# PSUM bank schedule of the dense expert-down tiles around the late transposes of the second gathered token group

A Trainium2 kernel in raw Bass, reviewed for correctness before it was run.

## The reference

~~~python
import math
import jax, jax.numpy as jnp
from jax import lax
import numpy as np
D_MODEL = 1024
BATCH = 1
SEQ = 512
DEPTH = 2
HEAD_DIM = 64
EPS = 1e-6
NEG = -1e30
A_HEADS = 8
A_PATTERNS = ((128, 1), (512, 4), (2048, 16))
A_BLOCK = 128
B_HEADS = 4
B_VDIM = 2 * HEAD_DIM
Q_BLOCK = 128
ATT_IN = 3 * A_HEADS * HEAD_DIM + 2 * (2 * B_HEADS * HEAD_DIM) + B_HEADS * B_VDIM
ATT_OUT = A_HEADS * HEAD_DIM + B_HEADS * B_VDIM
C_CHUNK = 128
C_GROUPS = 8
C_WIDTH = 2 * D_MODEL
C_GROUP_DIM = C_WIDTH // C_GROUPS
PEER_HEADS = 8
PEER_NKEYS = 128
PEER_EXPERTS = PEER_NKEYS * PEER_NKEYS
PEER_TOPK = 16
PEER_DKEY = 256
PEER_TOKEN_BLOCK = 128
kernel_name = 'hybrid_dilated_diff_sgu_peer'
def rms_norm(x, g):
    xf = x.astype(jnp.float32)
    y = xf * lax.rsqrt(jnp.mean(xf * xf, axis=-1, keepdims=True) + EPS)
    return (y * g.astype(jnp.float32)).astype(x.dtype)
def dilated_branch(q, k, v, window, dilation):
    b, s, h, dh = q.shape
    L = s // dilation
    span = window // dilation
    nb = -(-L // A_BLOCK)
    Lp = nb * A_BLOCK
    def to_sub(t):
        t = t.reshape(b, L, dilation, h, dh).transpose(0, 2, 3, 1, 4)
        t = jnp.pad(t, ((0, 0), (0, 0), (0, 0), (0, Lp - L), (0, 0)))
        return t.reshape(b, dilation, h, nb, A_BLOCK, dh)
    def with_prev(t):
        prev = jnp.pad(t, ((0, 0), (0, 0), (0, 0), (1, 0), (0, 0), (0, 0)))[:, :, :, :-1]
        return jnp.concatenate([prev, t], axis=4)
    qb = to_sub(q)
    kw = with_prev(to_sub(k))
    vw = with_prev(to_sub(v))
    scores = jnp.einsum('brhnqd,brhnkd->brhnqk', qb, kw).astype(jnp.float32) * (dh ** -0.5)
    qi = jnp.arange(nb)[:, None, None] * A_BLOCK + jnp.arange(A_BLOCK)[None, :, None]
    ki = (jnp.arange(nb)[:, None, None] - 1) * A_BLOCK + jnp.arange(2 * A_BLOCK)[None, None, :]
    dist = qi - ki
    valid = (dist >= 0) & (dist <= span) & (ki >= 0)
    scores = jnp.where(valid, scores, NEG)
    m = jnp.max(scores, axis=-1, keepdims=True)
    p = jnp.exp(scores - m)
    den = jnp.sum(p, axis=-1, keepdims=True)
    out = jnp.einsum('brhnqk,brhnkd->brhnqd', p, vw.astype(jnp.float32)) / den
    lse = (m + jnp.log(den))[..., 0]
    out = out.reshape(b, dilation, h, Lp, dh)[:, :, :, :L].transpose(0, 3, 1, 2, 4).reshape(b, s, h, dh)
    lse = lse.reshape(b, dilation, h, Lp)[:, :, :, :L].transpose(0, 3, 1, 2).reshape(b, s, h)
    return out, lse
def diff_attention(q1, q2, k1, k2, v, lam):
    b, s, h, dh = q1.shape
    nq = s // Q_BLOCK
    scale = dh ** -0.5
    kpos = jnp.arange(s)
    vf = v.astype(jnp.float32)
    def blockify(t):
        return t.reshape(b, nq, Q_BLOCK, h, dh).transpose(1, 0, 2, 3, 4)
    def one_block(args):
        qb1, qb2, start = args
        qpos = start + jnp.arange(Q_BLOCK)
        mask = kpos[None, :] <= qpos[:, None]
        def probs(qb, kk):
            sc = jnp.einsum('bqhd,bkhd->bhqk', qb, kk).astype(jnp.float32) * scale
            return jax.nn.softmax(jnp.where(mask, sc, NEG), axis=-1)
        a = probs(qb1, k1) - lam * probs(qb2, k2)
        return jnp.einsum('bhqk,bkhe->bqhe', a, vf)
    starts = jnp.arange(nq) * Q_BLOCK
    out = lax.map(one_block, (blockify(q1), blockify(q2), starts))
    return out.transpose(1, 0, 2, 3, 4).reshape(b, s, h, 2 * dh)
def attention_layer(x, norm_g, w_in, a_q_gain, a_k_gain, b_q_gain, b_k_gain,
                    lam_q1, lam_k1, lam_q2, lam_k2, b_sub_gain, w_out, lambda_init):
    b, s, _ = x.shape
    proj = rms_norm(x, norm_g) @ w_in
    aw = A_HEADS * HEAD_DIM
    bw = 2 * B_HEADS * HEAD_DIM
    aq, ak, av, bq, bk, bv = jnp.split(proj, [aw, 2 * aw, 3 * aw, 3 * aw + bw, 3 * aw + 2 * bw], axis=-1)
    aq = rms_norm(aq.reshape(b, s, A_HEADS, HEAD_DIM), a_q_gain)
    ak = rms_norm(ak.reshape(b, s, A_HEADS, HEAD_DIM), a_k_gain)
    av = av.reshape(b, s, A_HEADS, HEAD_DIM)
    outs, lses = [], []
    for window, dilation in A_PATTERNS:
        o, l = dilated_branch(aq, ak, av, window, dilation)
        outs.append(o)
        lses.append(l)
    wts = jax.nn.softmax(jnp.stack(lses), axis=0)
    out_a = jnp.sum(wts[..., None] * jnp.stack(outs), axis=0)
    bq = rms_norm(bq.reshape(b, s, B_HEADS, 2, HEAD_DIM), b_q_gain)
    bk = rms_norm(bk.reshape(b, s, B_HEADS, 2, HEAD_DIM), b_k_gain)
    bv = bv.reshape(b, s, B_HEADS, B_VDIM)
    lam = (jnp.exp(jnp.sum((lam_q1 * lam_k1).astype(jnp.float32)))
           - jnp.exp(jnp.sum((lam_q2 * lam_k2).astype(jnp.float32))) + lambda_init)
    out_b = diff_attention(bq[..., 0, :], bq[..., 1, :], bk[..., 0, :], bk[..., 1, :], bv, lam)
    out_b = rms_norm(out_b, b_sub_gain) * (1.0 - lambda_init)
    mixed = jnp.concatenate([out_a.reshape(b, s, aw), out_b.reshape(b, s, B_HEADS * B_VDIM)], axis=-1)
    return x + mixed.astype(x.dtype) @ w_out
def sgu_layer(x, norm_g, w_in, v_gain, w_spatial, b_spatial, w_out):
    b, s, _ = x.shape
    nc = s // C_CHUNK
    z = jax.nn.gelu(rms_norm(x, norm_g) @ w_in)
    u, v = jnp.split(z, 2, axis=-1)
    v = rms_norm(v, v_gain).reshape(b, nc, C_CHUNK, C_GROUPS, C_GROUP_DIM)
    causal = jnp.tril(jnp.ones((C_CHUNK, C_CHUNK), dtype=bool))
    ws = jnp.where(causal, w_spatial, 0.0)
    gate = jnp.einsum('gts,bnsgc->bntgc', ws, v) + b_spatial.T[None, None, :, :, None]
    y = (u * gate.reshape(b, s, C_WIDTH)) @ w_out
    return x + y.astype(x.dtype)
def peer_layer(x, norm_g, w_query, sub_keys, expert_down, expert_up):
    b, s, d = x.shape
    hn = rms_norm(x, norm_g).reshape(b * s // PEER_TOKEN_BLOCK, PEER_TOKEN_BLOCK, d)
    def block(xb):
        q = (xb @ w_query).reshape(-1, PEER_HEADS, 2, PEER_DKEY // 2)
        sc = jnp.einsum('thpc,hpkc->thpk', q, sub_keys).astype(jnp.float32)
        s1, i1 = lax.top_k(sc[:, :, 0], PEER_TOPK)
        s2, i2 = lax.top_k(sc[:, :, 1], PEER_TOPK)
        cand = (s1[..., :, None] + s2[..., None, :]).reshape(-1, PEER_HEADS, PEER_TOPK * PEER_TOPK)
        top, ci = lax.top_k(cand, PEER_TOPK)
        e1 = jnp.take_along_axis(i1, ci // PEER_TOPK, axis=-1)
        e2 = jnp.take_along_axis(i2, ci % PEER_TOPK, axis=-1)
        idx = e1 * PEER_NKEYS + e2
        g = jax.nn.softmax(top, axis=-1)
        hid = jax.nn.gelu(jnp.einsum('td,thkd->thk', xb, expert_down[idx]).astype(jnp.float32))
        return jnp.einsum('thk,thkd->td', (g * hid).astype(xb.dtype), expert_up[idx])
    y = lax.map(block, hn).reshape(b, s, d)
    return x + y.astype(x.dtype)
def setup_inputs(seed: int = 0) -> dict:
    key = jax.random.key(seed)
    keys = list(jax.random.split(key, 32))
    ne = (DEPTH + 1) // 2
    no = DEPTH // 2
    def nrm(shape, scale):
        return jax.random.normal(keys.pop(), shape, jnp.float32) * scale
    def gain(shape):
        return 1.0 + nrm(shape, 0.02)
    return {
        'x': nrm((BATCH, SEQ, D_MODEL), 1.0),
        'attn_norm_g': gain((ne, D_MODEL)),
        'attn_w_in': nrm((ne, D_MODEL, ATT_IN), D_MODEL ** -0.5),
        'a_q_gain': gain((ne, HEAD_DIM)),
        'a_k_gain': gain((ne, HEAD_DIM)),
        'b_q_gain': gain((ne, 2, HEAD_DIM)),
        'b_k_gain': gain((ne, 2, HEAD_DIM)),
        'lam_q1': nrm((ne, HEAD_DIM), 0.1),
        'lam_k1': nrm((ne, HEAD_DIM), 0.1),
        'lam_q2': nrm((ne, HEAD_DIM), 0.1),
        'lam_k2': nrm((ne, HEAD_DIM), 0.1),
        'b_sub_gain': gain((ne, B_VDIM)),
        'attn_w_out': nrm((ne, ATT_OUT, D_MODEL), ATT_OUT ** -0.5),
        'sgu_norm_g': gain((no, D_MODEL)),
        'sgu_w_in': nrm((no, D_MODEL, 2 * C_WIDTH), D_MODEL ** -0.5),
        'sgu_v_gain': gain((no, C_WIDTH)),
        'sgu_w_spatial': nrm((no, C_GROUPS, C_CHUNK, C_CHUNK), 0.5 * C_CHUNK ** -0.5),
        'sgu_b_spatial': 1.0 + nrm((no, C_GROUPS, C_CHUNK), 0.1),
        'sgu_w_out': nrm((no, C_WIDTH, D_MODEL), C_WIDTH ** -0.5),
        'ffn_norm_g': gain((DEPTH, D_MODEL)),
        'peer_w_query': nrm((DEPTH, D_MODEL, PEER_HEADS * PEER_DKEY), D_MODEL ** -0.5),
        'peer_sub_keys': nrm((DEPTH, PEER_HEADS, 2, PEER_NKEYS, PEER_DKEY // 2), (PEER_DKEY // 2) ** -0.5),
        'peer_down': nrm((DEPTH, PEER_EXPERTS, D_MODEL), D_MODEL ** -0.5),
        'peer_up': nrm((DEPTH, PEER_EXPERTS, D_MODEL), PEER_HEADS ** -0.5),
    }
def reference(x, attn_norm_g, attn_w_in, a_q_gain, a_k_gain, b_q_gain, b_k_gain,
              lam_q1, lam_k1, lam_q2, lam_k2, b_sub_gain, attn_w_out,
              sgu_norm_g, sgu_w_in, sgu_v_gain, sgu_w_spatial, sgu_b_spatial, sgu_w_out,
              ffn_norm_g, peer_w_query, peer_sub_keys, peer_down, peer_up):
    for layer in range(DEPTH):
        i = layer // 2
        if layer % 2 == 0:
            lambda_init = 0.8 - 0.6 * math.exp(-0.3 * layer)
            x = attention_layer(x, attn_norm_g[i], attn_w_in[i], a_q_gain[i], a_k_gain[i],
                                b_q_gain[i], b_k_gain[i], lam_q1[i], lam_k1[i], lam_q2[i], lam_k2[i],
                                b_sub_gain[i], attn_w_out[i], lambda_init)
        else:
            x = sgu_layer(x, sgu_norm_g[i], sgu_w_in[i], sgu_v_gain[i], sgu_w_spatial[i],
                          sgu_b_spatial[i], sgu_w_out[i])
        x = peer_layer(x, ffn_norm_g[layer], peer_w_query[layer], peer_sub_keys[layer],
                       peer_down[layer], peer_up[layer])
    return x
_drawn_inputs = setup_inputs
def setup_inputs(seed=0):
    import zlib
    import numpy as np
    out = dict(_drawn_inputs(seed))
    spreads = {}
    factors = {'a_q_gain': 4.673, 'a_k_gain': 4.399, 'sgu_norm_g': 3.098, 'sgu_v_gain': 6.929}
    for name, (base, spread) in spreads.items():
        noise = np.random.default_rng([zlib.crc32(name.encode()), seed]).standard_normal(out[name].shape)
        drawn = base * np.exp(spread * noise) if base else spread * noise
        out[name] = __import__('jax').numpy.asarray(drawn.astype(out[name].dtype))
    for name, factor in factors.items():
        out[name] = (out[name] * factor).astype(out[name].dtype)
    return out
~~~

## The kernel before

This version failed with a data race:

~~~text
PsumBankConflict: PSUM bank conflict (core 0): Activation READ(banks) and the earlier PE WRITE(banks) both use PSUM bank 7, partitions 0-31, and nothing orders them: the earlier instruction is PE instruction #5027 and engine Activation is only synchronized with PE instructions through #5011. Two engines may not access one 2048-byte PSUM bank within the same 32-partition quadrant at the same time, reads included and whether or not their bytes overlap (here partitions 0-127 on PE and 0-127 on Activation): the bank is one single-ported RAM per partition and the hardware does not arbitrate. On trn2 the NEFF runs to completion and NRT reports TRAINIUM_NC_ERROR_TYPE_PSUM_COLLISION (NRT_EXEC_COMPLETED_WITH_ERR, code 1004), a colliding read can return corrupted data and a colliding Activation or DVE write is mostly dropped; measured for every pairing of a PE write, an Activation read or write and a DVE read or write in one block, clean across quadrants and across banks. Order the two with a semaphore wait, or put them on different banks. (neuron-cc's scheduler fences such pairs, in a pass concourse does not run; Tile serializes the accesses to each PSUM bank.)
Prior Instruction I-16471 :  PE Matmult out=[dt.float32@banks_set+3968:[[4096, 128], [1, 128]]] in=[dt.float32@constants_set:[[512, 128], [1, 128]], dt.float32@operand_lo_set+8064:[[8192, 128], [1, 128]]] start_tensor_calc=False stop_tensor_calc=True tile_size=(128, 128) tile_position=(0, 0)  update:S[peer_x_rows]++1
[cut]
~~~

Parts that the change does not touch are left out, as marked.

~~~python
from contextlib import ExitStack
import concourse.bass as bass
from concourse import mybir
F32 = mybir.dt.float32
F32R = mybir.dt.float32r
U32 = mybir.dt.uint32
BF16 = mybir.dt.bfloat16
ALU = mybir.AluOpType
ACT = mybir.ActivationFunctionType
AX = mybir.AxisListType
P = 128
T = 512
TT = T // P
D = 1024
DC = D // P
EPS = 1e-6
TILE = 1024
RING = 4
WRING = 3
AHEAD = 2
NORM_RING = 4
HEADS_A = 8
HEADS_B = 4
DH = 64
LAMBDA_INIT = 0.8 - 0.6
PH = 8
KEYS = 128
TOPK = 16
WIDE = 4
DEEP = TOPK // WIDE
CAND = WIDE * TOPK + (TOPK - WIDE) * DEEP
GROUP = 8
GROUPS = KEYS // GROUP
GBLOCK = 32
NEVER = -3.0e38
CH = 16
GRP = 8
ATT_QK, ATT_V, ATT_OUT = 16, 8, 8
PQ, PDOWN, PUP = 2 * PH, KEYS, KEYS
SGU_V, SGU_U, SGU_OUT = 16, 16, 16
N_ATT = 0
N_PEER = [ATT_QK + ATT_V + ATT_OUT, 0]
N_SGU = N_PEER[0] + PQ + PDOWN + PUP
N_PEER[1] = N_SGU + SGU_V + SGU_U + SGU_OUT
N_TILES = N_PEER[1] + PQ + PDOWN + PUP
G_ATT, G_FFN, G_SGU, G_V, G_QK, G_SUB = 0, 8, 24, 32, 48, 64
N_GAIN = 65
G = P
X = 32
D0 = G + X
TD = T - D0
UNITS = TD // 8
GATE_BLOCKS = TD // GBLOCK
DOWN_RING, UP_RING = 6, 7
GROUP_ORDER = [0, GROUPS - 1] + list(range(1, GROUPS - 1))
PARTS = 4
PART_BLOCKS = [0, 3, 6, 9, GATE_BLOCKS]
GATE_STORED = [16 * (GATE_BLOCKS // 2), 16 * (GATE_BLOCKS - GATE_BLOCKS // 2)]
# ... lines 59 to 64 left out
LO_ON_DVE = [on_dve(n) for n in range(N_TILES)]
LO_COUNT = [sum(1 for m in range(n + 1) if LO_ON_DVE[m] == LO_ON_DVE[n]) for n in range(N_TILES)]
def build(nc, weight_tiles, down0, down1, up0, up1, x_t, gains, key_t, masks, consts, lam_in, ws_t, b_sp, out_t):
    hid_dram = nc.dram_tensor("hid_scratch", [GROUPS, P, GROUP * TD], F32, kind="Internal").ap()
    gate_dram = nc.dram_tensor("gate_scratch", [GROUPS, P, GATE_BLOCKS, GROUP * GBLOCK], F32, kind="Internal").ap()
    down_rows, up_rows = [down0, down1], [up0, up1]
    with ExitStack() as ctx:
        def sb(name, shape, dt=F32):
            return ctx.enter_context(nc.sbuf_tensor(name, shape, dt))
        def sem(name):
            return ctx.enter_context(nc.semaphore(name))
# ... lines 76 to 90 left out
        ps = ctx.enter_context(nc.psum_tensor("banks", [P, 8, 512], F32))
# ... lines 92 to 103 left out
        NORM = {"squared": DC, "summed": DC - 2, "totalled": 1, "mean": 1, "root": 1, "inverse": 1, "scaled": DC, "hi": DC, "lo_even": DC // 2, "lo_odd": DC // 2, "spread": 1}
# ... lines 105 to 115 left out
        PEER = {"keys_loaded": 16, "q_copied": PQ, "scored": PQ, "score_copied": PQ, "top_shifted": 1, "top_exp": 1, "routed": 2,
# ... lines 117 to 142 left out
        WAS = [{k: layer * total for k, total in PEER.items()} for layer in range(2)]
# ... lines 144 to 174 left out
        def normed_step(pe, n, out, s):
# ... lines 176 to 184 left out
            last.then_inc(tiles_done, 1)
        def columns_step(pe, n, out, x_hi, x_lo, start=True, stop=True, ready=None):
            b = n % WRING
            wait_lo(pe, n)
# ... lines 189 to 217 left out
        def norm_hi(act, s):
            act.wait_ge(s.mean, s.was["mean"] + 1)
            act.activation(root, root, ACT.Sqrt).then_inc(s.root, 1)
            for c in range(DC):
                act.wait_ge(s.scaled, s.was["scaled"] + c + 1)
                act.copy(oph[:, 0, c, :], nrm[:, c % NORM_RING, :]).then_inc(s.hi, 1)
        def norm_sum(pool, s, c):
            pool.wait_ge(s.squared, s.was["squared"] + c + 1)
# ... lines 226 to 242 left out
        def norm_dve(dve, s, col):
# ... lines 244 to 248 left out
            def odd_lo(c):
                dve.wait_ge(s.hi, s.was["hi"] + c + 1)
                dve.tensor_tensor(opl[:, 0, c, :], nrm[:, c % NORM_RING, :], oph[:, 0, c, :].bitcast(F32), ALU.subtract).then_inc(s.lo_odd, 1)
            for c in range(DC):
                if c >= NORM_RING:
# ... lines 254 to 259 left out
        def norm_pool(pool, s):
            for c in range(0, DC, 2):
                pool.wait_ge(s.hi, s.was["hi"] + c + 1)
                pool.tensor_tensor(opl[:, 0, c, :], nrm[:, c % NORM_RING, :], oph[:, 0, c, :].bitcast(F32), ALU.subtract).then_inc(s.lo_even, 1)
        qk = arena[:, 0:8192].rearrange("p (s t) -> p s t", s=16)
        vn = arena[:, 8192:12288].rearrange("p (t v) -> p t v", t=TT)
# ... lines 266 to 281 left out
        N_UNITS, N_JOBS = len(units), len(jobs)
        N_PAIRS, PAIRS_A = N_UNITS // 2, HEADS_A // 2 * TT
        job_of = [j for j, job in enumerate(jobs) for _ in job[3]]
        V_BANKS = ((4, 6, 7, 0), (1, 2, 3, 5))
        MIXED = 8
        HALF = DC // 2
        QK_A = ATT_QK // 2
        T_V, T_QKB, T_OUT = QK_A, QK_A + ATT_V, ATT_QK + ATT_V
        GROUP_AT = [PAIRS_A + 5 + k for k in range(DC)]
        LAST = N_PAIRS + 7
# ... lines 292 to 318 left out
        def attention_act(act):
# ... lines 320 to 365 left out
            def mixed_hi(c):
                if c < 4:
                    act.wait_ge(s_pv_used, c + 1)
                else:
                    act.wait_ge(m_scaled, c - 3)
                act.copy(oph[:, 1, c, :], mixed(c)).then_inc(m_hi, 1)
            for p in range(LAST):
                if p < PAIRS_A and p % 2 == 0:
# ... lines 374 to 412 left out
        def attention_pool(pool):
# ... lines 414 to 418 left out
            def mixed_lo(c):
                pool.wait_ge(m_hi, c + 1)
                pool.tensor_tensor(opl[:, 1, c, :], mixed(c), oph[:, 1, c, :].bitcast(F32), ALU.subtract).then_inc(m_lo, 1)
            for n in range(T_QKB):
                ahead_lo(pool, N_ATT + n)
            for p in range(LAST):
                if p < PAIRS_A and p % 2 == 0:
                    ahead_lo(pool, N_ATT + T_QKB + p // 2)
                if p in GROUP_AT[::2]:
# ... lines 428 to 442 left out
        def attention_pe(pe):
# ... lines 444 to 453 left out
            for k in range(QK_A):
# ... lines 455 to 458 left out
                else:
                    columns_step(pe, N_ATT + k, ps[:, qk_bank(k), :], oph[:, 0], opl[:, 0])
                if k:
                    head_sums(k - 1)
# ... lines 463 to 470 left out
            def half_step(n, out, base, w0, chunks, start, stop):
                b = n % WRING
                for i in range(HALF):
                    w = w0 + i * P
                    w_hi, w_lo = wh[:, b, w:w + P], wl[:, b, w:w + P]
                    x_hi, x_lo = oph[:, base, chunks + i, :], opl[:, base, chunks + i, :]
                    if base == 1:
                        pe.wait_ge(m_lo, chunks + i + 1)
                    pe.matmul(out, w_hi, x_hi, start=start and i == 0, stop=False)
                    pe.matmul(out, w_hi, x_lo, start=False, stop=False)
                    last = pe.matmul(out, w_lo, x_hi, start=False, stop=stop and i == HALF - 1)
                return last
            def qk_half(k, half):
# ... lines 484 to 518 left out
            def scores(p):
                for u in (2 * p, 2 * p + 1):
# ... lines 521 to 523 left out
                    else:
                        pe.wait_ge(s_masked, u - 1)
                    if kind == "B" and qt == 0:
                        pe.wait_ge(a_qk, QK_A + 2 * h + 2)
                for u in (2 * p, 2 * p + 1):
# ... lines 529 to 561 left out
            for p in range(LAST):
# ... lines 563 to 571 left out
                if p + 1 < N_PAIRS:
                    scores(p + 1)
                if 2 <= p <= PAIRS_A and p % 2 == 0:
                    pair_sums(QK_A + p // 2 - 1)
                for b in range(2):
# ... lines 577 to 606 left out
        def attention_dve(dve):
# ... lines 608 to 687 left out
            for p in range(LAST):
# ... lines 689 to 697 left out
                if p in GROUP_AT:
                    add_group(GROUP_AT.index(p), 6)
                if p < PAIRS_A and p % 2 == 1:
                    take_raw(QK_A + p // 2)
                for b in range(2):
# ... lines 703 to 721 left out
            for k in range(DC):
                add_group(DC + k, k % 4)
        hbuf = arena[:, 0:GROUP * TD].rearrange("p (s t) -> p s t", s=GROUP)
        cand = arena[:, 6144:6144 + PH * CAND].rearrange("p (h c) -> p h c", h=PH)
        cand_wide = cand[:, :, 0:WIDE * TOPK].rearrange("p h (a b) -> p h a b", a=WIDE)
# ... lines 727 to 754 left out
        x_down_f, x_down = side[:, 1152:1184], side[:, 1184:1216].bitcast(U32)
        x_gate_t, x_gate = side[:, 1216:1248], side[:, 1248:1280]
        hid_x, w_x, w_xt = side[:, 1280:1312], side[:, 1312:1344], side[:, 1344:1376]
        columns_t = side[:, 0:3 * TD].rearrange("p (q t) -> p q t", q=3)
        zeroed = side[:, 0:1088].rearrange("p (b z) -> p b z", b=2)
        oph_flat, opl_flat = (a.rearrange("p b c t -> p (b c t)") for a in (oph, opl))
        oh1 = oph_flat[:, 4096:6144].rearrange("p (b t i) -> p b t i", b=2, i=KEYS)
        eq2 = oph_flat[:, 6144:8192].rearrange("p (b t i) -> p b t i", b=2, i=KEYS)
        picked = arena[:, 6144:7168].bitcast(BF16).rearrange("p (h k a) -> p h k a", h=PH, k=TOPK)
        oh2 = arena[:, 6144:8192].rearrange("p (b t i) -> p b t i", b=2, i=KEYS)
        up_hi = [oph_flat[:, o:o + DC * TD].rearrange("p (c t) -> p c t", t=TD) for o in (4096, 0)]
        up_lo = [opl_flat[:, o:o + DC * TD].rearrange("p (c t) -> p c t", t=TD) for o in (4096, 0)]
        ring = [pair[:, :, :].rearrange("p b t -> p (b t)"), rows[:, 0, :], rows[:, 1, :]]
        ring += [arena[:, 2816:3840], arena[:, 3840:4864], arena[:, 4864:5888], arena[:, 15360:16384]]
        x_row = arena[:, 14336:15360].rearrange("p (d t) -> p d t", d=2)
        x_copies = [opl_flat[:, o:o + DC * P].rearrange("p (c t) -> p c t", c=DC) for o in (6144, 7168)]
        x_second = ps[:, 4:8:3, :]
        x_rows = ps[:, 5:7, :].rearrange("p b t -> p (b t)")
        acc = ps[:, 5:7, :]
        iota8 = ps[:, 4, 0:KEYS][:, None, :].to_broadcast([P, 8, KEYS])
        def gate_ps(u):
            return ps[:, 2 + u % 2, :].rearrange("p (t j) -> p t j", j=KEYS)
        def of_tokens(q, t0):
            return columns_t[:, q, t0:t0 + 8][:, :, None].to_broadcast([P, 8, KEYS])
        hid_in = [arena[:, o:o + GROUP * TD].rearrange("p (j t) -> p j t", j=GROUP) for o in (0, 5888)]
        gate_in = arena[:, 8704:8704 + 2 * GROUP * TD].rearrange("p (b n j t) -> p b n j t", b=2, n=GATE_BLOCKS, j=GROUP)
        def loaded_by(layer, g):
            whole, first = 32 * PARTS, 16 * PARTS
            if g % 2 == 0:
                return (layer * GROUPS // 2 + g // 2 + 1) * whole
            return (layer * GROUPS // 2 + g // 2 + 1) * whole - (layer + 1) * (whole - first)
        UNIT_FROM = 73
        UNIT_TILE = [UNIT_FROM + u * 7 // 8 for u in range(UNITS)]
        TURN_TILE = UNIT_FROM - 3
        ROUTE_DOTS, UNIT_DOTS, TAIL_DOTS = 54, 64, 10
        QUADS, QUADS_X = G // 4, X // 4
        DENSE = (0, 1, 7)
        QUAD_TILE = [13 + q * 12 // 5 for q in range(QUADS)] + [93 + q * 13 // 5 for q in range(QUADS_X)]
        X_TILE = [PDOWN + k * 11 // 4 for k in range(X)]
        X_FIRST = PDOWN - 6
        GATHER_X_AT = [PDOWN - 3] + [X_TILE[k] + 1 for k in range(X - 1)]
        W_TILE = 3
        def units_at(h):
            return [u for u in range(UNITS) if UNIT_TILE[u] == h]
        def quads_at(v):
            return [q for q in range(QUADS + QUADS_X) if QUAD_TILE[q] == v]
        def row_token(j):
            if j >= G:
                return X // 4 * (j % 4) + (j - G) // 4
            return G // 4 * (j % 4) + j // 4
        def dot_tile(k):
            if k < ROUTE_DOTS:
                return 15 + k * (TURN_TILE - 16) // ROUTE_DOTS
            k -= ROUTE_DOTS
            if k < UNIT_DOTS:
                return UNIT_TILE[k * UNITS // UNIT_DOTS]
            k -= UNIT_DOTS
            return UNIT_TILE[-1] + 1 + k
        def after_dot(k):
            return dot_tile(k) + (3 if k < ROUTE_DOTS else 1)
        GATHER_DOWN_AT = [13 + k // 2 if k < DOWN_RING else after_dot(k - DOWN_RING) for k in range(P)]
        UP_ORDER = [6] + [(P - DOWN_RING + i) % DOWN_RING for i in range(DOWN_RING)]
        GATHER_UP_AT = [PDOWN - 4] + [dot_tile(P - DOWN_RING + i) + 1 for i in range(DOWN_RING)]
        GATHER_UP_AT += [PDOWN + QUAD_TILE[(j - UP_RING) // 4] + 1 + (j - UP_RING) % 4 // 2 for j in range(UP_RING, D0)]
        DOWN_COUNT = [-(-(P - b) // DOWN_RING) for b in range(DOWN_RING)]
        UP_COUNT = [-(-(D0 - b) // UP_RING) for b in range(UP_RING)]
        def peer_sp(sp, layer):
            s, was, n0 = peer, WAS[layer], N_PEER[layer]
            ready, value = (att_added, 2 * DC) if layer == 0 else (g_added, DC)
            for m in range(PQ):
                load_tile(sp, n0 + m)
                if m == 3:
                    sp.wait_ge(ready, value)
                    sp.dma_start(keys, key_t[layer]).then_inc(s.keys_loaded, 16)
            def store_hid(q):
                sp.wait_ge(s.gelu_done, was["gelu_done"] + 4 * q + 4)
                sp.dma_start(hid_dram[q // 2, :, q % 2 * 4 * TD:(q % 2 + 1) * 4 * TD],
                             hbuf[:, q % 2 * 4:q % 2 * 4 + 4, :]).then_inc(s.hid_stored[q % 2], 16)
            def store_gates(n):
                sp.wait_ge(s.gate_copied, was["gate_copied"] + 8 * n + 8)
                dst = gate_dram[:, :, n, :].rearrange("g p r -> p g r")
                sp.dma_start(dst, gstage[:, 1 - n % 2, :, :].rearrange("p (g j) t -> p g (j t)", g=GROUPS)).then_inc(s.gate_stored[1 - n % 2], 16)
            def load_hid(g, part):
# ... lines 838 to 841 left out
                sp.dma_start(hid_in[b][:, w * part:w * part + w, :].rearrange("p j t -> p (j t)"),
                             hid_dram[GROUP_ORDER[g], :, w * TD * part:w * TD * (part + 1)]).then_inc(s.group_loaded[b], 16)
            def load_gate(g, part):
                b, n0, n1 = 1 - g % 2, PART_BLOCKS[part], PART_BLOCKS[part + 1]
                sp.dma_start(gate_in[:, b, n0:n1, :, :].rearrange("p n j t -> p (n j t)"),
                             gate_dram[GROUP_ORDER[g], :, n0:n1, :].rearrange("p n r -> p (n r)")).then_inc(s.group_loaded[b], 16)
            HID_AT = [UNIT_TILE[-1] + d for d in (8, 9, 10, 11)]
            GATE_AT = [UNIT_TILE[-1] + d for d in (10, 11, 12, 13)]
            gate_slots = {UNIT_TILE[4 * n + 3] + 7: n for n in range(GATE_BLOCKS)}
            for h in range(PDOWN):
                load_tile(sp, n0 + PQ + h)
                if h >= 11 and h % 4 == 3 and (h - 11) // 4 < 2 * (GROUPS - 1):
                    store_hid((h - 11) // 4)
                if h in gate_slots:
# ... lines 856 to 860 left out
                if h in GATE_AT:
                    if h == GATE_AT[0]:
                        sp.wait_ge(s.gate_stored[1], (layer + 1) * GATE_STORED[1])
                    load_gate(0, GATE_AT.index(h))
            u0 = n0 + PQ + PDOWN
            for k in range(RING):
                load_tile(sp, u0 + k)
                load_gate(1, k)
            for v in range(PUP):
                g, k = v // 8, v % 8
                if v + RING < PUP:
                    load_tile(sp, u0 + v + RING)
                if k == 2 and g + 2 < GROUPS:
                    sp.wait_ge(s.gated_lo, was["gated_lo"] + 8 * (g + 1))
                if 2 <= k < 2 + PARTS and g + 2 < GROUPS:
                    load_hid(g + 2, k - 2)
                if 3 <= k < 3 + PARTS and g + 2 < GROUPS:
                    load_gate(g + 2, k - 3)
        def peer_act(act, layer):
            s, was, n0 = peer, WAS[layer], N_PEER[layer]
            if layer == 0:
                act.wait_ge(att_added, 2 * DC)
# ... lines 883 to 885 left out
            norm_hi(act, pn[layer])
            for m in range(PQ):
                ahead_hi(act, n0 + m)
                act.wait_ge(tiles_done, n0 + m + 1)
                if m >= 2:
                    act.wait_ge(s.scored, was["scored"] + m - 1)
                act.copy(pair[:, m % 2, :], ps[:, m % 4, :]).then_inc(s.q_copied, 1)
            def gated_hi(g, j):
                if j == 0 and g >= 1:
                    act.wait_ge(tiles_done, n0 + PQ + PDOWN + 8 * (g - 1))
                act.wait_ge(s.gated, was["gated"] + 8 * g + j + 1)
                act.copy(up_hi[g % 2][:, j, :], hid_in[1 - g % 2][:, j, :]).then_inc(s.gated_hi, 1)
            def scale(u):
                act.wait_ge(s.equals, was["equals"] + u + 1)
                for t in range(8):
                    last = act.mul(oh2[:, u % 2, t, :], eq2[:, u % 2, t, :].bitcast(F32), columns_t[:, 2, 8 * u + t:8 * u + t + 1])
                last.then_inc(s.g_scaled, 1)
            def evacuate(u):
                for q in (2 * u, 2 * u + 1):
                    n = q // 8
                    act.wait_ge(s.gate_made, was["gate_made"] + q + 1)
                    if q % 8 == 0 and n >= 2:
                        act.wait_ge(s.gate_stored[1 - n % 2], layer * GATE_STORED[1 - n % 2] + 16 * (n // 2))
                    t0 = q % 8 * 4
                    act.copy(gstage[:, 1 - n % 2, :, t0:t0 + 4], gate_ps(q).rearrange("p t j -> p j t")).then_inc(s.gate_copied, 1)
            for h in range(PDOWN):
                ahead_hi(act, n0 + PQ + h)
                if h == 6:
                    act.wait_ge(pn[layer].lo_even, pn[layer].was["lo_even"] + DC // 2)
                    act.wait_ge(pn[layer].lo_odd, pn[layer].was["lo_odd"] + DC // 2)
                    for part, operand in enumerate((oph, opl)):
                        tokens = operand[:, 0, :, G:D0].bitcast(F32)[:, :, None, :].to_broadcast([P, DC, G // X, X])
                        act.copy(x_copies[part].rearrange("p c (r t) -> p c r t", r=G // X), tokens).then_inc(s.x_copied, 1)
                if h == TURN_TILE - 1:
                    act.wait_ge(s.top_shifted, was["top_shifted"] + 1)
                    act.activation(g_all, g_all, ACT.Exp).then_inc(s.top_exp, 1)
                if h == UNIT_FROM:
                    act.wait_ge(s.turn_copied, was["turn_copied"] + 1)
                for u in units_at(h):
                    scale(u)
                    if u:
                        evacuate(u - 1)
                if h == UNIT_TILE[-1] + 1:
                    evacuate(UNITS - 1)
                act.wait_ge(tiles_done, n0 + PQ + h + 1)
                if h >= 8 and h % 4 == 0:
                    act.wait_ge(s.hid_stored[h // 4 % 2], was["hid_stored"] + 16 * (h // 8))
                act.activation(hbuf[:, h % 8, :], ps[:, DENSE[h % 3], 0:TD], ACT.Gelu_apprx_tanh).then_inc(s.gelu_done, 1)
                if h >= PDOWN - 4:
                    for j in range(2 * (h - PDOWN + 4), 2 * (h - PDOWN + 4) + 2):
                        gated_hi(0, j)
            def place_w(c):
                if c < 2:
                    act.wait_ge(s.w_copied, was["w_copied"] + 1)
                else:
                    act.wait_ge(s.quads, was["quads"] + 4 * (c - 1))
                dst = zeroed[:, c % 2, 31:543].rearrange("p (g i r) -> p g i r", g=4, i=4)[:, :, :, 0]
                if c < QUADS // 4:
                    act.copy(dst, w_t.rearrange("p (g m) -> p g m", g=4)[:, :, 4 * c:4 * c + 4]).then_inc(s.z_ready, 1)
                else:
                    act.wait_ge(s.w_x, was["w_x"] + 1)
                    m0 = 4 * c - QUADS
                    act.copy(dst, w_xt.rearrange("p (g m) -> p g m", g=4)[:, :, m0:m0 + 4]).then_inc(s.z_ready, 1)
            for v in range(PUP):
                ahead_hi(act, n0 + PQ + PDOWN + v)
                if v == W_TILE:
                    act.wait_ge(s.dotted, was["dotted"] + P)
                    act.activation(hid_g, hid_g, ACT.Gelu_apprx_tanh).then_inc(s.hid_g, 1)
                if v == W_TILE + 4:
                    act.wait_ge(s.w_turned, was["w_turned"] + 1)
                    act.copy(w_t, ps[:, 5, 0:P]).then_inc(s.w_copied, 1)
                    act.wait_ge(s.z_cleared, was["z_cleared"] + 1)
                    place_w(0)
                    place_w(1)
                if v == X_TILE[-1] - PDOWN + 2:
                    act.wait_ge(s.x_dotted, was["x_dotted"] + X)
                    act.activation(hid_x, hid_x, ACT.Gelu_apprx_tanh).then_inc(s.hid_x, 1)
                for c in range(2, (QUADS + QUADS_X) // 4):
                    if v == QUAD_TILE[4 * c] - 2:
                        place_w(c)
                if v == QUAD_TILE[QUADS - 1] + 2:
                    act.wait_ge(s.quads, was["quads"] + QUADS)
                    act.copy(x_row, acc).then_inc(s.acc_copied, 1)
                if v == QUAD_TILE[-1] + 2:
# ... lines 970 to 972 left out
                if v // 8 + 1 < GROUPS:
                    gated_hi(v // 8 + 1, v % 8)
                elif layer == 0 and v % 8:
                    c = v % 8 - 1
                    if c % 4 == 0:
# ... lines 978 to 980 left out
        def peer_pool(pool, layer):
            s, was, n0 = peer, WAS[layer], N_PEER[layer]
            norm_pool(pool, pn[layer])
            for m in range(PQ):
                ahead_lo(pool, n0 + m)
            def gather_down(k):
                if k == 0:
# ... lines 988 to 1013 left out
            for h in range(PDOWN + PUP):
                ahead_lo(pool, n0 + PQ + h)
                for k in range(X):
                    if GATHER_X_AT[k] == h:
                        gather_second(k)
                for k in range(P):
                    if GATHER_DOWN_AT[k] == h:
                        gather_down(k)
                for j in range(D0):
                    if GATHER_UP_AT[j] == h:
                        gather_up(j)
                c = h - PDOWN - PUP + DC - 1
                if layer == 0 and c >= 1:
                    norm_sum(pool, sn, c)
        def peer_pe(pe, layer):
            s, was, n0 = peer, WAS[layer], N_PEER[layer]
            norm_total(pe, pn[layer])
            norm_spread(pe, pn[layer])
            def scores(hp):
# ... lines 1033 to 1037 left out
                                     start=True, stop=True)
                last.then_inc(s.scored, 1)
            for m in range(PQ):
                if m >= 4:
                    pe.wait_ge(s.q_copied, was["q_copied"] + m - 3)
                if m == 0:
                    normed_step(pe, n0, ps[:, 0, :], pn[layer])
                else:
                    columns_step(pe, n0 + m, ps[:, m % 4, :], oph[:, 0], opl[:, 0])
                if m == 1:
                    for c in range(DC):
                        out = x_rows[:, c * P:(c + 1) * P]
                        pe.matmul(out, oph[:, 0, c, 0:G].bitcast(F32), ident, start=True, stop=False)
                        pe.matmul(out, opl[:, 0, c, 0:G].bitcast(F32), ident, start=False, stop=True)
                    pe.wait_ge(s.keys_loaded, was["keys_loaded"] + 16)
                if m:
                    scores(m - 1)
            scores(PQ - 1)
            pe.wait_ge(s.q_copied, was["q_copied"] + PQ)
            def gates_of(u):
                pe.wait_ge(s.onehots, was["onehots"] + u + 1)
                pe.wait_ge(s.g_scaled, was["g_scaled"] + u + 1)
                for q in (2 * u, 2 * u + 1):
                    if q >= 2:
                        pe.wait_ge(s.gate_copied, was["gate_copied"] + q - 1)
                    out = gate_ps(q)
                    for t in range(4):
                        b, tk = u % 2, q % 2 * 4 + t
                        last = pe.matmul(out[:, t, :], oh1[:, b, tk, :].bitcast(F32), oh2[:, b, tk, :], start=t == 0, stop=True,
                                         skip_group_check=True)
                    last.then_inc(s.gate_made, 1)
            for h in range(PDOWN):
                if h == 2:
                    pe.wait_ge(s.score_copied, was["score_copied"] + 2 * PH)
                if h >= 3:
                    pe.wait_ge(s.gelu_done, was["gelu_done"] + h - 2)
                columns_step(pe, n0 + PQ + h, ps[:, DENSE[h % 3], 0:TD], oph[:, 0, :, D0:T], opl[:, 0, :, D0:T])
                if h == TURN_TILE:
                    pe.wait_ge(s.routed, was["routed"] + 2)
                    for q, src in enumerate((e1, e2, g_all.rearrange("p t h k -> p t (h k)"))):
                        for tt in range(1, TT):
                            pe.transpose(ps[:, 2 + q, (tt - 1) * P:tt * P], src[:, tt, :], ident)
                    pe.transpose(ps[:, 4, T - P:T], experts_f, ident).then_inc(s.turned, 1)
                for u in units_at(h):
                    gates_of(u)
                if h == X_FIRST:
                    pe.wait_ge(s.onehots, was["onehots"] + UNITS)
                    pe.wait_ge(s.x_copied, was["x_copied"] + 2)
                    for c in range(DC):
                        out = ps[:, (4, 7)[c // 4], c % 4 * P:(c % 4 + 1) * P]
                        pe.matmul(out, x_copies[0][:, c, :].bitcast(F32), ident, start=True, stop=False)
                        last = pe.matmul(out, x_copies[1][:, c, :].bitcast(F32), ident, start=False, stop=True)
                    last.then_inc(s.x_rows, 1)
            u0 = n0 + PQ + PDOWN
            pe.wait_ge(s.gelu_done, was["gelu_done"] + PDOWN)
            pe.wait_ge(s.gate_copied, was["gate_copied"] + 2 * UNITS)
            def rows_up(q):
                c, i = q // 4, q % 4
                pe.wait_ge(s.z_ready, was["z_ready"] + c + 1)
                for j in range(4 * q, 4 * q + 4):
                    pe.wait_ge(up_gathered[j % UP_RING], 16 * (layer * UP_COUNT[j % UP_RING] + j // UP_RING + 1))
                if q == 0:
                    pe.wait_ge(s.w_copied, was["w_copied"] + 1)
                if q == QUADS:
                    pe.wait_ge(s.acc_copied, was["acc_copied"] + 1)
                if q in (0, QUADS):
                    for d in range(2):
                        pe.matmul(acc[:, d, :], zeroed[:, 1, 0:1].to_broadcast([P, P]), ring[UP_ORDER[4 * q % UP_RING]][:, d * 512:(d + 1) * 512],
                                  start=True, stop=False, skip_group_check=True)
                for d in range(2):
                    for g in range(4):
                        z0 = 32 * (4 * g + i) + 31 - q % QUADS
                        last = pe.matmul(acc[32 * g:32 * g + 32, d, :], zeroed[:, c % 2, z0:z0 + 32],
# ... lines 1111 to 1113 left out
            for v in range(PUP):
                if v >= 4:
                    pe.wait_ge(s.added, was["added"] + v - 3)
                g = v // 8
                columns_step(pe, u0 + v, ps[:, v % 4, 0:TD], up_hi[g % 2], up_lo[g % 2],
                             ready=(lambda c, g=g: pe.wait_ge(s.gated_lo, was["gated_lo"] + 8 * g + c + 1)) if v % 8 == 0 else None)
                if v == W_TILE + 3:
# ... lines 1121 to 1135 left out
        def peer_dve(dve, layer):
            s, was, n0 = peer, WAS[layer], N_PEER[layer]
            norm_dve(dve, pn[layer], G_FFN + layer * DC)
            for hp in range(2 * PH):
# ... lines 1140 to 1254 left out
            for q in range(3):
                dve.tensor_copy(columns_t[:, q, :], ps[:, 2 + q, X:X + TD])
            dve.tensor_copy(x_gate_t, ps[:, 4, 0:X])
            link(dve.tensor_copy(x_down_f, ps[:, 3, 0:X]))
# ... lines 1259 to 1261 left out
            link(dve.tensor_copy(ps[:, 4, 0:KEYS], iota))
            for u in range(UNITS):
                if u >= 2:
                    dve.wait_ge(s.gate_made, was["gate_made"] + 2 * u - 2)
                dve.tensor_tensor(eq2[:, u % 2], iota8, of_tokens(1, 8 * u), ALU.is_equal).then_inc(s.equals, 1)
                dve.tensor_tensor(oh1[:, u % 2], iota8, of_tokens(0, 8 * u), ALU.is_equal).then_inc(s.onehots, 1)
                dot_until(ROUTE_DOTS + UNIT_DOTS * (u + 1) // UNITS)
            dot_until(P)
            dve.wait_ge(s.g_scaled, was["g_scaled"] + UNITS)
            dve.memset(side[:, 0:1088], 0.0).then_inc(s.z_cleared, 1)
            dve.transpose(x_gate, x_gate_t)
# ... lines 1273 to 1275 left out
            def gate_slice(g, j):
                b = 1 - g % 2
                dve.wait_ge(s.group_loaded[b], loaded_by(layer, g))
                if g == 1:
                    dve.wait_ge(s.gelu_done, was["gelu_done"] + PDOWN - GROUP + j + 1)
                dve.tensor_tensor(hid_in[b][:, j, :].rearrange("p (n t) -> p n t", n=GATE_BLOCKS),
                                  hid_in[b][:, j, :].rearrange("p (n t) -> p n t", n=GATE_BLOCKS), gate_in[:, b, :, j, :],
# ... lines 1283 to 1290 left out
            for j in range(GROUP):
                gated_lo(0, j)
            u0 = n0 + PQ + PDOWN
            for v in range(PUP):
                g, k = v // 8, v % 8
                if v + AHEAD < PUP and LO_ON_DVE[u0 + v + AHEAD]:
                    split_lo(dve, u0 + v + AHEAD, lo_dve)
                for x in range(X):
# ... lines 1299 to 1312 left out
                if v == QUAD_TILE[-1] + 5:
                    for half in range(2):
                        dve.wait_ge(s.acc_turned, was["acc_turned"] + 2 + half + 1)
                        columns = xt[:, 4 * half:4 * half + 4, G:D0].rearrange("p c (g m) -> p c g m", g=4)
                        sums = ps[:, (7, 4)[half], :].rearrange("p (c g m) -> p c g m", c=4, g=4)[:, :, :, 0:X // 4]
                        dve.tensor_tensor(columns, columns, sums, ALU.add).then_inc(s.rows_added, 1)
                if g + 1 < GROUPS:
                    gate_slice(g + 1, k)
                dve.wait_ge(tiles_done, u0 + v + 1)
                dve.tensor_tensor(xt[:, k, D0:T], xt[:, k, D0:T], ps[:, v % 4, 0:TD], ALU.add).then_inc(s.added, 1)
                if g + 1 < GROUPS:
                    gated_lo(g + 1, k)
# ... lines 1325 to 1328 left out
        GATE_LAG = 8
# ... lines 1330 to 1342 left out
        def sgu_act(act):
# ... lines 1344 to 1346 left out
            for s in range(SGU_V):
                ahead_hi(act, N_SGU + s)
                if s % 4 == 3:
                    b = s // 4
                    act.wait_ge(tiles_done, N_SGU + s + 1)
                    for tt in range(TT):
                        act.activation(sv[:, tt, b * 512:(b + 1) * 512], ps[:, b % 2 * 4 + tt, :], ACT.Gelu_apprx_tanh).then_inc(g_v, 1)
            def y_split(c):
                if c == DC:
                    act.wait_ge(tiles_done, N_SGU + SGU_V + SGU_U)
                act.wait_ge(g_y, c + 1)
                act.copy(oph[:, y_buf(c), c % DC, :], pair[:, c % 2, :]).then_inc(y_hi, 1)
            for s in range(SGU_U):
                ahead_hi(act, N_SGU + SGU_V + s)
                act.wait_ge(tiles_done, N_SGU + SGU_V + s + 1)
                act.activation(su[:, s, :], ps[:, s % 4, :], ACT.Gelu_apprx_tanh).then_inc(g_u, 1)
                if s == 4:
                    act.wait_ge(g_vs, 2)
# ... lines 1365 to 1379 left out
        def sgu_pool(pool):
# ... lines 1381 to 1384 left out
            def y_rest(c):
                pool.wait_ge(y_hi, c + 1)
                pool.tensor_tensor(opl[:, y_buf(c), c % DC, :], pair[:, c % 2, :], oph[:, y_buf(c), c % DC, :].bitcast(F32),
                                   ALU.subtract).then_inc(y_lo, 1)
            for s in range(SGU_V + SGU_U):
# ... lines 1390 to 1402 left out
        def sgu_pe(pe):
# ... lines 1404 to 1416 left out
            for s in range(SGU_V):
                if s < 4:
                    wait_norm_lo(pe, sn, 2 * s)
                    wait_norm_lo(pe, sn, 2 * s + 1)
                if s % 4 == 0 and s >= 8:
                    pe.wait_ge(g_v, (s // 4 - 1) * TT)
                rows_step(pe, N_SGU + s, range(s // 4 % 2 * 4, s // 4 % 2 * 4 + TT), s % 4)
            for s in range(SGU_U):
                if s == 0:
                    pe.wait_ge(g_v, 3 * TT)
                if s >= 4:
                    pe.wait_ge(g_u, s - 3)
                columns_step(pe, N_SGU + SGU_V + s, ps[:, s % 4, :], oph[:, 0], opl[:, 0])
                if s >= GATE_LAG:
                    gate(s - GATE_LAG)
            for s in range(SGU_OUT):
# ... lines 1433 to 1435 left out
                if s == 11:
                    pe.wait_ge(g_added, 1)
                columns_step(pe, N_SGU + SGU_V + SGU_U + s, ps[:, o % 7, :], oph[:, 1 - half], opl[:, 1 - half], start=half == 0, stop=half == 1,
                             ready=(lambda c, half=half: pe.wait_ge(y_lo, DC * half + c + 1)) if s in (0, 4) else None)
                if s < 4:
# ... lines 1441 to 1518 left out
def kernel(**inputs):
# ... lines 1520 to 1547 left out
    pairs = [np.tile(a["a_q_gain"][0], 2)] * 4 + [np.tile(a["a_k_gain"][0], 2)] * 4
# ... lines 1549 to 1559 left out
    consts = np.stack([eye, np.ones((128, 128)), np.kron(np.eye(2), np.ones((64, 64))), np.tile(np.arange(128), (128, 1))],
# ... lines 1561 to 1578 left out
    for name, v in arrays.items():
        arrays[name] = np.ascontiguousarray(v)
        args.append(nc.dram_tensor(name, v.shape, mb.dt.from_np(v.dtype), kind="ExternalInput").ap())
    args.append(nc.dram_tensor("out_t", (128, 8, 512), F32, kind="ExternalOutput").ap())
# ... lines 1583 to 1586 left out
~~~

## The change

The dense half of the PEER layer multiplies 128 expert-down tiles into three rotating PSUM banks, and ScalarE applies gelu out of them. Late in that loop TensorE lays out the rows of 32 further gathered tokens in banks 4 and 7, so the rotation should have left bank 7 by then. A function `dense(h)` replaces the fixed table: from `DENSE_TO` on, every third tile goes to bank 3, which the gate products no longer need. One added TensorE wait holds that switch until ScalarE has copied out all gate products.

~~~diff
--- before.py
+++ after.py
@@ -787,9 +787,11 @@
         UNIT_TILE = [UNIT_FROM + u * 7 // 8 for u in range(UNITS)]
         TURN_TILE = UNIT_FROM - 3
         ROUTE_DOTS, UNIT_DOTS, TAIL_DOTS = 54, 64, 10
         QUADS, QUADS_X = G // 4, X // 4
-        DENSE = (0, 1, 7)
+        DENSE_TO = UNIT_TILE[-1] + 5
+        def dense(h):
+            return 3 if h % 3 == 2 and h >= DENSE_TO else (0, 1, 7)[h % 3]
         QUAD_TILE = [13 + q * 12 // 5 for q in range(QUADS)] + [93 + q * 13 // 5 for q in range(QUADS_X)]
         X_TILE = [PDOWN + k * 11 // 4 for k in range(X)]
         X_FIRST = PDOWN - 6
         GATHER_X_AT = [PDOWN - 3] + [X_TILE[k] + 1 for k in range(X - 1)]
@@ -929,9 +931,9 @@
                     evacuate(UNITS - 1)
                 act.wait_ge(tiles_done, n0 + PQ + h + 1)
                 if h >= 8 and h % 4 == 0:
                     act.wait_ge(s.hid_stored[h // 4 % 2], was["hid_stored"] + 16 * (h // 8))
-                act.activation(hbuf[:, h % 8, :], ps[:, DENSE[h % 3], 0:TD], ACT.Gelu_apprx_tanh).then_inc(s.gelu_done, 1)
+                act.activation(hbuf[:, h % 8, :], ps[:, dense(h), 0:TD], ACT.Gelu_apprx_tanh).then_inc(s.gelu_done, 1)
                 if h >= PDOWN - 4:
                     for j in range(2 * (h - PDOWN + 4), 2 * (h - PDOWN + 4) + 2):
                         gated_hi(0, j)
             def place_w(c):
@@ -1070,9 +1072,11 @@
                 if h == 2:
                     pe.wait_ge(s.score_copied, was["score_copied"] + 2 * PH)
                 if h >= 3:
                     pe.wait_ge(s.gelu_done, was["gelu_done"] + h - 2)
-                columns_step(pe, n0 + PQ + h, ps[:, DENSE[h % 3], 0:TD], oph[:, 0, :, D0:T], opl[:, 0, :, D0:T])
+                if h == DENSE_TO:
+                    pe.wait_ge(s.gate_copied, was["gate_copied"] + 2 * UNITS)
+                columns_step(pe, n0 + PQ + h, ps[:, dense(h), 0:TD], oph[:, 0, :, D0:T], opl[:, 0, :, D0:T])
                 if h == TURN_TILE:
                     pe.wait_ge(s.routed, was["routed"] + 2)
                     for q, src in enumerate((e1, e2, g_all.rearrange("p t h k -> p t (h k)"))):
                         for tt in range(1, TT):
~~~

## The check

The check is the build for the chip, then a run in the instruction-level simulator with its race detector on. The run must end, and the outputs must be finite and agree with the reference within bounds. The ways it can end:

A. it passes
B. a data race: two accesses to the same memory (SBUF, PSUM or DRAM) that nothing orders, a PSUM bank conflict among them
C. a semaphore race: a wait that different increments can meet, or an increment or clear that is not ordered with a wait and can change what the wait sees
D. deadlock or hang: instructions wait on each other for ever, whether the build finds the cycle, the simulator stops, or the run times out
E. NaN or inf turns up in an output or on the way
F. wrong values: finite, but they differ from the reference by more than the check allows
G. a read of memory that was never written or still holds another tile's data, or an access out of bounds
H. the build refuses the kernel: no space, an operand or instruction that the hardware rules do not allow, or a check of the builder such as low-precision accumulation
I. the chip stops the program with an error

## The review, before the run

**Numbers.** `TD` = 512 − 160 = 352, `UNITS` = 44, and `UNIT_TILE[-1]` = 73 + 43·7//8 = 110. So `DENSE_TO` = 115 and `X_FIRST` = 122. Since 115 % 3 = 1, the last dense tile in bank 7 is h = 113. Tiles 116, 119, 122 and 125 use bank 3.

**Bank 7, the old conflict.** At h = 122 PE writes `ps[:, (4, 7)[c // 4], ...]` right after its columns step. Tile 122 formerly sat in bank 7 with its gelu still pending, and tile 125 would also have overwritten `x_second`. Now the last ScalarE read of bank 7 is gelu 113. Before tile 122 PE passes `pe.wait_ge(s.gelu_done, was["gelu_done"] + h - 2)`, which is 120 and covers gelu 0 to 119. Closed. No dense tile touches bank 7 afterwards.

**Bank 3, the new tenant.** Odd gate products use it through `gate_ps`.
- The last ones are written at h = 110, and ScalarE copies them in `evacuate(UNITS - 1)` at its h = 111.
- `gate_copied` rises once per q, 88 per layer. The new wait asks for `was["gate_copied"] + 2 * UNITS` at h = 115, before the first bank-3 tile.
- The earlier DVE reads of bank 3 (the `columns_t` and `x_down_f` copies) precede the one-hots that `gates_of` waited for.

**Rotation across the switch.** Tile h needs the gelu of h − 3 at most. Tile 119 waits for 117, which covers gelu 116 in bank 3. Tiles 122 and 125 follow the same rule. ScalarE and PE both call `dense(h)`, so the two sides agree.

**Deadlock at the new wait.** ScalarE at h = 111 needs `gate_made` 88, issued by PE at h = 110.
- `evacuate(40)`, at ScalarE h = 108, needs the store of block 8, at SP h = 110. That store needs `gate_copied` 72, reached at ScalarE h = 104.
- SP's `load_tile` for 110 reuses the slot of tile 106, which ScalarE splits at h = 104.
- The hid store that ScalarE h = 108 waits for is at SP h = 111 and needs tile 107, split at h = 105.
- Nothing in this chain waits for PE at 115 or later.

**Into the up loop.** `columns_step` there uses banks 0 to 3. PE first waits for `gelu_done` + `PDOWN` and for all `gate_copied`, so bank 3 is free at v = 3.

**Bank 4.** PE waits for `onehots` + `UNITS` before overwriting the iota. DVE issues each `equals` before the matching one-hot, so both readers are covered.

**`x_copies` against `up_lo[0]`.** They overlap at 6144 to 6912. `gated_hi(0, 0)` follows gelu 124, which waits for tile 124, and PE issues that after the h = 122 reads. DVE's low parts follow the high parts, so this is ordered.

**Accumulation.** Every dense `columns_step` opens its bank with the default `start=True`, and the gate groups in bank 3 are already closed. Each `x_second` quarter finishes its two matmuls before the next `start=True` clears the bank's written bits. This matches the zero-region rule in the Trainium skill's PSUM page.

**Second layer.** The wait uses `was`, so it scales with the layer. ScalarE alone increments `gate_copied` in the code shown.

**Later X path.** The first acc copy at v = 89 follows the `x_dotted` wait at v = 87. PE resets `acc` only after `acc_copied`. The token order 8g + m agrees in `row_token`, `place_w` and the final `sums`. These close as far as they are visible.

**Least trust.** The previous run stopped at the h = 122 conflict, so the code after that point has no shown run behind it. The bodies of `gather_second`, the second `acc` copy and the transposes back into banks 7 and 4 are not shown. A reuse race or wrong index there would appear only now. The changed lines themselves check out.

Chances: A 0.72, B 0.12, C 0.02, D 0.03, E 0.01, F 0.06, G 0.02, H 0.01, I 0.01.

Forecast: A

## The result

The version passed the check.

## Why

**The earlier conflict.** The message names a PE write at `banks_set+3968`. One partition holds 8 × 512 floats, and 3968 = 7 × 512 + 384, so this is bank 7, fourth quarter. The instruction has `start_tensor_calc=False stop_tensor_calc=True` and `update:S[peer_x_rows]++1`, so it is the second matmul of c = 7 in the `h == X_FIRST` block.

That block issues 8 × 2 = 16 matmuls, and 5027 − 5011 = 16. This fits if the waits carry no number of their own. On that count ScalarE was synchronized through the end of the dense tile just before, and the read in the message is the gelu of that tile. `X_FIRST` is 122 and 122 % 3 = 2, so the old table put tile 122 in bank 7. The wait printed just ahead of its gelu is for `tiles_done`, which says nothing of the 16 matmuls behind it.

**Bank 7 now.** `DENSE_TO` is 110 + 5 = 115. The last dense tile in bank 7 is 113, and tile 122 lies in bank 3. At h = 122 PE passes `pe.wait_ge(s.gelu_done, was["gelu_done"] + h - 2)`, which is 120 gelus, so gelu 113 is long finished. Tile 125 no longer lands on `x_second` either.

**Bank 3 now.** The odd gate products end with unit 43, which PE issues at h = 110. ScalarE copies them in `evacuate(UNITS - 1)` on its trip 111, ahead of gelu 111. The added `pe.wait_ge(s.gate_copied, was["gate_copied"] + 2 * UNITS)` asks for all 88 copies at h = 115. The first bank-3 tile is 116, and within the bank each tile waits for the gelu of the tile three earlier.

**After the loop.** The up tiles use `ps[:, v % 4, 0:TD]`. PE first waits for `gelu_done` + `PDOWN`, so the gelu of tile 125 has left bank 3.

**Slips that would break it (not run).**
- A switch at 123 or later leaves tile 122 in bank 7 and brings the same conflict back. Any value up to 122 keeps this conflict out, though not every such value is safe.
- A switch at 110 puts the new wait in PE's trip 110, ahead of `gates_of(43)` in the same trip. ScalarE's 88th copy needs `gate_made` from those matmuls, so PE would wait for work behind its own wait.
- Changing only PE's call would leave ScalarE reading bank 7 for tiles that PE wrote to bank 3.

**What is not settled.** The added wait may not be needed. At h = 115 PE already waits for 113 gelus, and ScalarE issues gelu 112 after `evacuate(UNITS - 1)`. No run without the wait is shown. The bodies of `gather_second` and the last transposes are left out above. The pass covers them as run, but their ordering cannot be argued line by line here.

## On a chip

The ScalarE page of the Trainium skill says that the chip evaluates an activation as a piecewise cubic from a table, fitted to an error budget per function. Nothing shown says how the simulator computes `Gelu_apprx_tanh`, so the error on a chip is open, and so is the run time.

## The review in hindsight

The review was right. The step that decided it was the count for bank 7: the last dense tile there is 113, and PE at h = 122 has already waited for 120 gelus. It then checked bank 3, the new home, just as closely: last writer at h = 110, last copy at ScalarE trip 111, switch at 115. It also walked the new wait for a cycle through the store of gate block 8 and the tile ring.

Two small omissions remain. It placed the earlier conflict at h = 122 without counting it out of the message, although the offset 3968, the `peer_x_rows` update and the gap of 16 instructions would have shown it. It also rested bank 3 on the new wait, which is sound, without noting that the gelu wait at h = 115 covers gelu 112, which ScalarE issues after the last evacuation, so the order may have been there already.

The place it trusted least, the second-token path behind h = 122, held in the run.

## What to carry to other kernels

When a buffer moves to another PSUM bank to end a conflict, check both ends: the last reader of the old bank before its next writer, and the last user of the new bank before the move. The Trainium skill's PSUM page makes the unit of conflict the bank and 32-partition quadrant, so disjoint columns do not help. When the switch depends on a loop index, compute the index of the last old use and the first new use, and confirm that writer and reader take the bank from the same function. Put a new wait after the instructions, on the same engine, that feed what it waits for.
